# A change to a kernel

A Trainium2 kernel in Tile. Each change is traced through the code before it is run; then its result is given, and at the end why.

## The inputs

From the reference program:

~~~python
D_MODEL = 1024
BATCH = 1
SEQ = 1024
DEPTH = 1
DEC_BATCH = 8
DEC_SEQ = 1
PAST_LEN = 8192
PAGE_SIZE = 128
N_META = 16
D_MIX = D_MODEL
HG_WIDTH = D_MIX // 2
HG_HEAD_DIM = 128
HG_HEADS = HG_WIDTH // HG_HEAD_DIM
HG_CHUNK = 64
SSM_WIDTH = D_MIX - HG_WIDTH
SSM_HEAD_DIM = 64
SSM_HEADS = SSM_WIDTH // SSM_HEAD_DIM
SSM_GROUPS = 2
SSM_STATE = 128
SSM_CHUNK = 128
CONV_WIDTH = 4
CONV_DIM = SSM_WIDTH + 2 * SSM_GROUPS * SSM_STATE
D_FF = 2816
D_IN_PROJ = 4 * HG_WIDTH + SSM_WIDTH + CONV_DIM + SSM_HEADS
SPLITS = (HG_WIDTH, 2 * HG_WIDTH, 3 * HG_WIDTH, 4 * HG_WIDTH,
          4 * HG_WIDTH + SSM_WIDTH, 4 * HG_WIDTH + SSM_WIDTH + CONV_DIM)
EPS = 1e-6
kernel_name = 'hymba_hgrn2_mamba2_macaron_step'
_drawn_inputs = setup_inputs
def setup_inputs(seed: int = 0) -> dict:
    key = jax.random.key(seed)
    ks = jax.random.split(key, 32)
    f32 = jnp.float32
    def nrm(k, shape, scale):
        return scale * jax.random.normal(k, shape, f32)
    L = DEPTH
    dt0 = jnp.exp(jax.random.uniform(ks[20], (L, SSM_HEADS), f32, math.log(1e-3), math.log(1e-1)))
    return {
        'x_prompt': nrm(ks[0], (BATCH, SEQ, D_MODEL), 1.0),
        'x_sample': nrm(ks[1], (DEC_BATCH, DEC_SEQ, D_MODEL), 1.0),
        'state_hgrn': nrm(ks[2], (L, DEC_BATCH, HG_HEADS, HG_HEAD_DIM, HG_HEAD_DIM), 0.3),
        'state_ssm': nrm(ks[3], (L, DEC_BATCH, SSM_HEADS, SSM_HEAD_DIM, SSM_STATE), 0.1),
        'state_conv': nrm(ks[4], (L, DEC_BATCH, CONV_WIDTH - 1, CONV_DIM), 1.0),
        'meta_tokens': nrm(ks[5], (N_META, D_MODEL), 1.0),
        'lb_logits': nrm(ks[6], (L + 1, HG_WIDTH), 0.5),
        'norm_ffn1': 1.0 + nrm(ks[7], (L, D_MODEL), 0.02),
        'w_ffn1_gate': nrm(ks[8], (L, D_MODEL, D_FF), D_MODEL ** -0.5),
        'w_ffn1_up': nrm(ks[9], (L, D_MODEL, D_FF), D_MODEL ** -0.5),
        'w_ffn1_down': nrm(ks[10], (L, D_FF, D_MODEL), D_FF ** -0.5),
        'norm_mix': 1.0 + nrm(ks[11], (L, D_MODEL), 0.02),
        'w_in': nrm(ks[12], (L, D_MODEL, D_IN_PROJ), D_MODEL ** -0.5),
        'hg_norm': 1.0 + nrm(ks[13], (L, HG_WIDTH), 0.02),
        'conv_w': nrm(ks[14], (L, CONV_WIDTH, CONV_DIM), CONV_WIDTH ** -0.5),
        'conv_b': nrm(ks[15], (L, CONV_DIM), 0.01),
        'dt_bias': dt0 + jnp.log(-jnp.expm1(-dt0)),
        'a_log': jnp.log(jax.random.uniform(ks[21], (L, SSM_HEADS), f32, 1.0, 16.0)),
        'd_skip': 1.0 + nrm(ks[16], (L, SSM_HEADS), 0.1),
        'ssm_norm': 1.0 + nrm(ks[17], (L, SSM_WIDTH), 0.02),
        'w_out': nrm(ks[18], (L, D_MIX, D_MODEL), D_MIX ** -0.5),
        'norm_ffn2': 1.0 + nrm(ks[19], (L, D_MODEL), 0.02),
        'w_ffn2_gate': nrm(ks[22], (L, D_MODEL, D_FF), D_MODEL ** -0.5),
        'w_ffn2_up': nrm(ks[23], (L, D_MODEL, D_FF), D_MODEL ** -0.5),
        'w_ffn2_down': nrm(ks[24], (L, D_FF, D_MODEL), D_FF ** -0.5),
        'norm_final': 1.0 + nrm(ks[25], (D_MODEL,), 0.02),
    }
def setup_inputs(seed=0):
    import zlib
    import numpy as np
    out = dict(_drawn_inputs(seed))
    spreads = {}
    factors = {'norm_ffn1': 4.262,
     'hg_norm': 8.0,
     'conv_b': 4.043,
     'ssm_norm': 5.452,
     'norm_ffn2': 8.0,
     'norm_final': 2.804}
    for name, (base, spread) in spreads.items():
        noise = np.random.default_rng([zlib.crc32(name.encode()), seed]).standard_normal(out[name].shape)
        drawn = base * np.exp(spread * noise) if base else spread * noise
        out[name] = __import__('jax').numpy.asarray(drawn.astype(out[name].dtype))
    for name, factor in factors.items():
        out[name] = (out[name] * factor).astype(out[name].dtype)
    return out
~~~

## The kernel

This version passes the check below. Parts that the changes do not touch are left out, as marked.

~~~python
import math
from contextlib import ExitStack
import concourse.bass as bass
import concourse.tile as tile
from concourse import mybir
from concourse.masks import make_identity
from concourse._compat import with_exitstack
F32 = mybir.dt.float32
F32R = mybir.dt.float32r
U8 = mybir.dt.uint8
AF = mybir.ActivationFunctionType
ALU = mybir.AluOpType
PSUM = bass.MemoryType.PSUM
DRAM = bass.MemoryType.DRAM
P = 128
D = 1024
KT = D // P
NM = 16
SEQ = 1024
TP = NM + SEQ
NS = 8
T = TP + NS
DFF = 2816
EPS = 1e-6
Q = T // 4
CHUNKS = [(0, 350), (350, 350), (700, 348)]
CW = 350
SW = 1056
# ... lines 29 to 34 left out
class Pack:
    def __init__(self, K, tag="s"):
        self.K = K
        self.tag = tag
        self.left = 0
    def tile(self, shape, dt=F32):
        n = 1
        for s in shape[1:]:
            n *= s
        if n > self.left:
            self.cur = self.K.slot(self.tag)
            self.left = SW
        t = self.cur[: shape[0], SW - self.left : SW - self.left + n]
        self.left -= n
        if len(shape) == 3:
            t = t.rearrange("p (a b) -> p a b", a=shape[1])
        elif len(shape) == 4:
            t = t.rearrange("p (a b c) -> p a b c", a=shape[1], b=shape[2])
        return t
class Core:
    def __init__(self, ctx, tc):
        self.nc = tc.nc
        self.tc = tc
        ent = ctx.enter_context
        self.const = ent(tc.tile_pool(name="const", bufs=1))
# ... lines 60 to 70 stand in the diff
    def slot(self, tag, w=SW, dt=F32):
        t = self.big.tile([P, SW], dt, tag=tag, name=self.uid(tag), bufs=SLOTS[tag])
        return t[:, :w]
    def t(self, w=CW):
        t = self.tmp.tile([P, 2 * Q], F32, tag="t", name=self.uid("t"), bufs=9)
        return t[:, :w]
# ... lines 77 to 84 stand in the diff
        return Pack(self, tag)
    def ws(self, dt=F32R):
        return self.wsp.tile([P, 1024], dt, tag="ws", name=self.uid("ws"))
    def weights(self, ap):
        n, c = 512 // ap.shape[-1], ap.shape[-1]
        out = []
        for part in [ap[:, b] for b in range(ap.shape[1])] if len(ap.shape) == 4 else [ap[:, k : k + n] for k in range(0, ap.shape[1], n)]:
            raw = self.raw()
            self.nc.sync.dma_start(raw.rearrange("p (k c) -> p k c", k=n), part)
            out.append(self.split_w(raw))
        return [[t[:, 512 * i + k * c : 512 * i + k * c + c] for t in out for k in range(n)] for i in range(2)]
    def split_w(self, raw, t=None):
        t = self.ws() if t is None else t
        w = raw.shape[1]
        self.split(raw, t[:, :w], t[:, 512 : 512 + w])
        return t
    def split(self, src, hi, lo):
        self.nc.scalar.copy(hi, src)
        self.nc.vector.tensor_sub(lo, src, hi.bitcast(F32))
    def mm3(self, ps, whi, wlo, xhi, xlo, first, last, more=False):
        mm = self.nc.tensor.matmul
        mm(ps, whi, xhi, start=first, stop=False, skip_group_check=more)
        mm(ps, whi, xlo, start=False, stop=False, skip_group_check=more)
        mm(ps, wlo, xhi, start=False, stop=last, skip_group_check=more)
    def rstd(self, out, ps, w, after=None):
        nc = self.nc
        if after is not None:
            with self.tc.issue_after(after.ins):
# ... lines 113 to 117 left out
        nc.scalar.activation(q, ps, AF.Ln, bias=self.eps)
        nc.scalar.activation(r, q, AF.Exp, scale=-0.5, bias=self.lna)
        nc.vector.scalar_tensor_tensor(q, r, -1.0, r, ALU.mult, ALU.mult)
        nc.vector.scalar_tensor_tensor(q, ps, EPS, q, ALU.add, ALU.mult)
        nc.vector.scalar_tensor_tensor(out, q, 3.0 * 2.0 ** (-2.0 / 3.0), r, ALU.add, ALU.mult)
def rstd_wide(K, v, r, after):
    nc = K.nc
    with K.tc.issue_after(after.ins):
        ld = nc.scalar.preload_act_table_set("natural_log_exp_and_others")
    with K.tc.issue_after(ld.ins):
        parts = [(v[:, s : s + T // 2], r[:, s : s + T // 2]) for s in (0, T // 2)]
        for vp, rp in parts:
            nc.scalar.activation(rp, vp, AF.Ln)
        for vp, rp in parts:
            nc.scalar.activation(rp, rp, AF.Exp, scale=-0.5, bias=K.lna)
        nc.vector.tensor_mul(v, v, r)
        nc.vector.scalar_tensor_tensor(v, v, -1.0, r, ALU.mult, ALU.mult)
        nc.vector.scalar_tensor_tensor(r, v, 3.0 * 2.0 ** (-2.0 / 3.0), r, ALU.add, ALU.mult)
class Norm:
    def __init__(self, K, h):
        self.K, self.h = K, h
        self.rt = {}
        self.sq = {}
    def r(self, q):
        return self.rt[q // 2][:, (q % 2) * Q : (q % 2) * Q + Q]
    def add(self, k, q):
        K = self.K
        hs = self.h[k][:, q * Q : q * Q + Q]
        if k == 0:
            self.sq[q] = K.t(Q)
            self.an = K.nc.scalar.activation(self.sq[q], hs, AF.Square)
        else:
            t = K.t(Q)
            self.an = K.nc.scalar.activation(t, hs, AF.Square)
            K.nc.gpsimd.tensor_add(self.sq[q], self.sq[q], t)
    def end(self, q, table=True):
        K = self.K
        if q % 2 == 0:
            self.rt[q // 2] = K.t(2 * Q)
        ps = K.psm()
        K.nc.tensor.matmul(ps[:, :Q], K.ones[D], self.sq[q], start=True, stop=True)
        K.rstd(self.r(q), ps[:, :Q], Q, self.an if table else None)
def new_x(K):
    K.xhi, K.xlo = ([K.slot("u", T, F32R) for k in range(KT)] for i in range(2))
def plain_x(K, norm, wcol, q):
    cs = slice(q * Q, q * Q + Q)
    xn = {}
    def job(k):
        if k < KT:
            xn[k] = K.t(Q)
            K.nc.vector.scalar_tensor_tensor(xn[k], norm.h[k][:, cs], wcol[:, k : k + 1], norm.r(q), ALU.mult, ALU.mult)
            K.nc.scalar.copy(K.xhi[k][:, cs], xn[k])
        if k > 0:
            K.nc.vector.tensor_sub(K.xlo[k - 1][:, cs], xn[k - 1], K.xhi[k - 1][:, cs].bitcast(F32))
    return [lambda k=k: job(k) for k in range(KT + 1)]
ORDER = (1, 6, 2, 5, 7, 3, 4)
class Blocks:
    def __init__(self, K, half):
        self.K, self.half = K, half
        self.b, self.op = {}, {}
    def scaled(self, norm, wcol):
        for p, k0, n in ((1, 0, 0), (7, 0, 1), (2, 4, 0), (3, 4, 1)):
            q = 2 * self.half + n
            self.b[p] = self.K.slot("u", T)
            for k in range(4):
                self.K.nc.vector.scalar_tensor_tensor(self.b[p][:, k * Q : k * Q + Q], norm.h[k0 + k][:, q * Q : q * Q + Q], wcol[:, k0 + k : k0 + k + 1], norm.r(q), ALU.mult, ALU.mult)
    def sums(self):
        K, b = self.K, self.b
        nc = K.nc
        for p, x, y in ((5, 7, 1), (6, 3, 5), (7, 3, 7), (4, 2, 6)):
            if p not in b:
                b[p] = K.slot("u", T)
            nc.vector.tensor_sub(b[p], b[x], b[y])
    def split(self, p):
        K = self.K
        self.op[p] = K.slot("u", T, F32R), K.slot("u", T, F32R)
        K.split(self.b[p], *self.op[p])
def proj(K, wh, wl, evac, chunks=(0, 1, 2)):
    for c in chunks:
        c0, w = CHUNKS[c]
        ps = K.psum()[:, :w]
        for k in range(KT):
            K.mm3(ps, wh[k], wl[k], K.xhi[k][:, c0 : c0 + w], K.xlo[k][:, c0 : c0 + w], k == 0, k == KT - 1)
        evac(c0, w, ps)
def proj_first(K, units):
    for c in range(3):
        for wh, wl, evac in units:
            proj(K, wh, wl, evac, (c,))
class Steps:
    def __init__(self):
        self.steps = []
        self.at = {}
    def before(self, i, fn):
        self.at.setdefault(max(i, 0), []).append(fn)
    def add(self, mm, post=None):
        self.steps.append((mm, post))
    def run(self):
        for i, (mm, post) in enumerate(self.steps):
            for fn in self.at.pop(i, ()):
                fn()
            mm()
            if post:
                post()
# ... lines 221 to 405 stand in the diff
    nc = K.nc
    cst = K.const
    K.ident = cst.tile([P, P], F32, name="ident")
    make_identity(nc, K.ident)
    K.ones = {}
    for n in (1, D):
        K.ones[n] = cst.tile([P, P], F32, name=f"ones{n}")
        nc.vector.memset(K.ones[n], 1.0 / n)
    K.eps = cst.tile([P, 1], F32, name="eps")
    nc.vector.memset(K.eps, EPS)
    K.lna = cst.tile([P, 1], F32, name="lna")
    nc.vector.memset(K.lna, -math.log(2.0) / 3.0)
def parameters(K, a):
# ... lines 419 to 427 left out
    ps = K.psm()
    nc.tensor.transpose(ps[:, :n], prm[:n, :], K.ident[:n, :n])
    K.col = K.const.tile([P, n], F32, name="col")
    nc.vector.tensor_copy(K.col, ps[:, :n])
    K.pc = {name: K.col[:, o : o + r] for name, (o, r) in off.items()}
def constants_mix(K, a):
    nc = K.nc
    cst = K.const
    K.st = K.pack()
    K.tri = cst.tile([P, P], F32, name="tri")
    nc.gpsimd.affine_select(K.tri, K.ones[1], pattern=[[1, P]], compare_op=ALU.is_ge, fill=0.0, base=0, channel_multiplier=-1)
    K.mid = cst.tile([P, P], U8, name="mid")
    nc.gpsimd.tensor_copy(K.mid, K.ident)
    K.mask = {}
    for m in LEVELS[:5]:
        nb = 64 // m
        f = K.sml.tile([P, 64], F32, tag="mf", name=K.uid("mf"))
        fv = f.rearrange("p (b i) -> p b i", i=m)
        on = K.ones[1][:, :64].rearrange("p (b i) -> p b i", i=m)
        nc.gpsimd.affine_select(fv, on, pattern=[[-2 * m, nb], [0, m]], compare_op=ALU.is_ge, fill=0.0, base=0, channel_multiplier=1)
# ... lines 448 to 450 left out
        K.mask[m] = u
    l0, l1 = K.pc["lb_logits"][:, 0:4], K.pc["lb_logits"][:, 4:8]
    e = K.st.tile([P, 12])
# ... lines 454 to 459 left out
    K.lb = cst.tile([P, 4], F32, name="lb")
    K.oml = cst.tile([P, 4], F32, name="oml")
    nc.vector.tensor_mul(K.lb, e[:, 0:4], e[:, 8:12])
    nc.vector.tensor_scalar(K.oml, K.lb, -1.0, 1.0, ALU.mult, ALU.add)
    K.dtb = K.st.tile([P, 8])
    nc.sync.dma_start(K.dtb, a["dt_bias"].to_broadcast([P, 8]))
    K.an = K.st.tile([P, 8])
# ... lines 467 to 469 left out
    K.dcol = K.st.tile([P, 4])
    for hf in range(2):
        nc.sync.dma_start(K.dcol[64 * hf : 64 * hf + 64, :], a["d_skip"].rearrange("l (j f) -> f l j", f=2)[hf].to_broadcast([64, 4]))
    K.sel16 = cst.tile([16, 8], F32, name="sel16")
    s2 = K.sml.tile([16, 8], F32, tag="s2", name="s2", bufs=1)
# ... lines 475 to 477 left out
def token_rows(i, meta, prompt, sample):
    if i == 0:
        return [(0, NM, meta), (NM, P - NM, prompt[0 : P - NM, :])] if meta is not None else [(NM, P - NM, prompt[0 : P - NM, :])]
# ... lines 481 to 484 left out
class Input:
    def __init__(self, K, a, wcol, ops):
        self.K, self.wcol, self.ops = K, wcol, ops
        nc = K.nc
        meta, prompt, sample = a["meta_tokens"], a["x_prompt"][0], a["x_sample"].rearrange("b s d -> (b s) d")
        self.x, self.xs, self.n = [], {}, []
        for i in range(9):
            xt = K.slot("s" if i < 8 else "u", w=D)
            n = 0
            for r0, nr, src in token_rows(i, meta, prompt, sample):
                (nc.scalar if i % 2 else nc.sync).dma_start(xt[r0 : r0 + nr], src)
                n = r0 + nr
            self.x.append(xt)
            self.n.append(n)
        self.st = K.sml.tile([P, 3, 9], F32, tag="st0", name="st0", bufs=1)
        nc.vector.memset(self.st, 1.0)
        self.d = K.dram.tile([D, T], F32, name="xT")
    def norm(self, tiles):
        nc = self.K.nc
        for i in tiles:
            n = self.n[i]
            self.xs[i] = self.K.slot("u", w=D)
# ... lines 507 to 513 left out
    def place(self, i):
        K = self.K
        nc = K.nc
        n = self.n[i]
        for b in range(2):
# ... lines 519 to 522 left out
            for q in range(4):
                c0, c1 = max(P * i, q * Q), min(P * i + n, q * Q + Q)
                if c0 < c1:
# ... lines 526 to 528 left out
                    dst = blk[p].rearrange("p (k t) -> p k t", k=4)[:, :, c0 - q * Q : c1 - q * Q]
# ... lines 530 to 532 left out
        K = self.K
# ... lines 534 to 551 left out
def ssm_project(K, a, o):
# ... lines 553 to 563 left out
        ps = K.psum()
# ... lines 565 to 570 left out
    ps = K.psm()
# ... lines 572 to 575 left out
    K.xs = []
    def unit(k):
        rt = K.slot("u", w=T + 3)
        nc.gpsimd.memset(rt[:, 0:3], 0.0)
        left = [3]
# ... lines 581 to 604 left out
    proj_first(K, [unit(k) for k in range(3)])
# ... lines 606 to 610 left out
def ssm_decay(K, dtT):
    nc = K.nc
    ps = K.psm()
# ... lines 614 to 616 left out
    st = K.st
    def small(name):
        return st.tile([P, 80])
    K.dt = small("dt")
# ... lines 621 to 643 left out
    K.da = da
# ... lines 645 to 649 left out
    K.cum = small("cum")
# ... lines 651 to 653 left out
    last = small("last")
    nc.vector.tensor_copy(last[:, 0:72], pc_[:, 128:200])
    K.wdec = small("wdec")
# ... lines 657 to 660 left out
    K.ecl = small("ecl")
# ... lines 662 to 666 left out
    K.cumd = K.dram.tile([72, P], F32, name="cumd")
    nc.sync.dma_start(K.cumd, ct)
def ssm_scan(K, a, o):
    nc = K.nc
    st = K.st
# ... lines 672 to 675 left out
    for c, (t0, n) in enumerate(CT):
# ... lines 677 to 681 left out
        cs = slice(t0, t0 + n)
# ... lines 683 to 706 left out
        py = K.psm()
# ... lines 708 to 721 left out
        ps = K.psm()
# ... lines 723 to 737 left out
    K.y = xs
def ssm_samples(K, a, o):
# ... lines 740 to 746 left out
    st = K.pack()
# ... lines 748 to 795 left out
        def ev(c0, w, ps, y=K.y[i]):
# ... lines 797 to 803 left out
def ssm_norm(K, g, tag):
# ... lines 805 to 810 left out
    for c0, w in CHUNKS:
        cs = slice(c0, c0 + w)
        ps = K.psm()[:, :w]
# ... lines 814 to 819 left out
def hgrn_project(K, a, hd, which, jobs=3):
# ... lines 821 to 830 left out
        nc.scalar.activation(k, ps, AF.Sigmoid, scale=-1.0)
# ... lines 832 to 839 left out
    def load(x):
        ahead.append(K.weights(wv[:, :, cols[x] + hd * P : cols[x] + hd * P + P]))
# ... lines 842 to 853 left out
def hgrn_scan(K, a, o, hd, u):
# ... lines 855 to 857 left out
        return K.sml.tile([r, w], F32, tag=tag, name=K.uid(tag), bufs=1)
# ... lines 859 to 861 left out
    for half in range(2):
        ps = K.psm()
# ... lines 864 to 867 left out
    ps = K.psm()
# ... lines 869 to 874 left out
    qs = small("qs", P, 24)
    for i, src in enumerate((q, f, kg)):
# ... lines 877 to 886 left out
    for half in range(2):
        ps = K.psm()
        for i in range(4):
            cs = slice(512 * half + P * i, 512 * half + P * (i + 1))
# ... lines 891 to 895 left out
    for li, m in enumerate(LEVELS):
        nb = 64 // m
        w = TP if m < 16 else 1024
        ps = K.psm()
# ... lines 900 to 923 left out
        fn = fp.tile([P, n])
# ... lines 925 to 930 left out
    for half in range(2):
        ps = K.psm()
# ... lines 933 to 936 left out
    ps = K.psm()
# ... lines 938 to 941 left out
    for part in range(3):
        pu = K.psm()
        cc = range(4 * part, min(4 * part + 4, NC))
        for c in cc:
            i = c - 4 * part
            lk, lv = (kt[:, P * c : P * c + P], vt[:, P * c : P * c + P]) if c < 8 else (kt8, vt8)
            nc.tensor.matmul(pu[:, i * P : (i + 1) * P], lk, lv, start=True, stop=True)
        for c in cc:
            i = c - 4 * part
            dst = ss[:, c] if c < 8 else s9
            if c == 0:
                nc.vector.tensor_copy(dst, pu[:, 0:P])
            else:
                fc = fe[:, c : c + 1] if c < 8 else f16[:, 64:65]
                nc.vector.scalar_tensor_tensor(dst, ss[:, c - 1], fc, pu[:, i * P : (i + 1) * P], ALU.mult, ALU.add)
    nc.sync.dma_start(o["hgrn_prompt"][0, 0, hd], s9)
    pieces = []
    for half in range(2):
        po = K.psm()
        for i in range(4):
            c = 4 * half + i
# ... lines 963 to 966 left out
        pieces.append((po, 512 * half, 512))
    po8 = K.psm()
    nc.tensor.matmul(po8[:, 0:16], vt8, p8, start=True, stop=False)
    nc.tensor.matmul(po8[:, 0:16], ss[:, 7], qf[:, 1024:TP], start=False, stop=True)
    def samples(b0):
        sb = K.raw().rearrange("p (b v) -> p b v", b=4)
        vb = K.raw().rearrange("p (b v) -> p b v", b=4)
        nc.sync.dma_start(sb, a["state_hgrn"][0, b0 : b0 + 4, hd].rearrange("b k v -> k b v"))
        nc.sync.dma_start(vb, vd[b0 : b0 + 4].partition_broadcast(P))
        nc.gpsimd.tensor_mul(sb, sb, qs[:, 8 + b0 : 12 + b0, None].broadcast_to([P, 4, P]))
        nc.gpsimd.tensor_mul(vb, vb, qs[:, 16 + b0 : 20 + b0, None].broadcast_to([P, 4, P]))
        nc.gpsimd.tensor_add(sb, sb, vb)
        for i in range(4):
            b = b0 + i
            nc.tensor.matmul(po8[:, 16 + b : 17 + b], sb[:, i], qs[:, b : b + 1], start=True, stop=True)
        nc.sync.dma_start(o["hgrn_sample"][0, b0 : b0 + 4, hd].rearrange("b k v -> k b v"), sb)
    K.jobs += [lambda: samples(0), lambda: samples(4)]
    pieces.append((po8, 1024, 24))
    return pieces
def hgrn_out(K, hd, pieces, g, tag):
    nc = K.nc
    v, r = K.slot(tag, w=T), K.slot(tag, w=T)
    for ps, c0, w in pieces:
        cs = slice(c0, c0 + w)
        nc.scalar.activation(v[:, cs], ps[:, :w], AF.Square)
        nc.vector.scalar_tensor_tensor(g[:, cs], ps[:, :w], K.pc["hg_norm"][:, hd : hd + 1], g[:, cs], ALU.mult, ALU.mult)
    for ps, c0, w in pieces:
        cs = slice(c0, c0 + w)
        pr = K.psm()
        nc.tensor.matmul(pr[:, :w], K.ones[1], v[:, cs], start=True, stop=True)
        an = nc.scalar.activation(v[:, cs], pr[:, :w], AF.Identity, scale=1.0 / P, bias=K.eps)
    rstd_wide(K, v, r, an)
    nc.vector.tensor_mul(g, g, r)
def out_proj(K, a, h, part, ops, half, after=None):
    wv = a["w_out"][0].rearrange("(b s k p) c -> s p b k c", p=P, s=2, b=2)[part]
    for u in range(4):
        wh, wl = K.weights(wv[:, :, :, u * 256 : (u + 1) * 256])
        for ot in (2 * u, 2 * u + 1):
            os_ = slice((ot % 2) * P, (ot % 2) * P + P)
            for q in (2 * half, 2 * half + 1):
                cs = slice(q * Q, q * Q + Q)
                ps = K.psum()[:, :Q]
                for k in range(4):
                    hi, lo = ops[k]
                    K.mm3(ps, wh[k][:, os_], wl[k][:, os_], hi[:, cs], lo[:, cs], k == 0, k == 3)
                K.nc.vector.tensor_add(h[ot][:, cs], h[ot][:, cs], ps)
                if after:
                    after(ot, q)
def final(K, a, o, h, nf, yt, i):
    nc = K.nc
    t0, n = P * i, min(P, T - P * i)
    pss = []
    st = K.sml.tile([P, 4], F32, tag="ssq", name=K.uid("ssq"))
    for b in range(2):
        ps = K.psm()
        for k in range(4):
            nc.tensor.transpose(ps[:n, k * P : (k + 1) * P], h[4 * b + k][:, t0 : t0 + n], K.ident)
        nc.scalar.activation(yt[:n, 512 * b : 512 * b + 512], ps[:n], AF.Square, accum_out=st[:n, b : b + 1])
        pss.append(ps)
    nc.vector.tensor_add(st[:n, 0:1], st[:n, 0:1], st[:n, 1:2])
    token_rstd(K, st[:n, 0:1], st[:n, 2:3], st[:n, 3:4])
    for b in range(2):
        qs = slice(512 * b, 512 * b + 512)
        nc.vector.scalar_tensor_tensor(yt[:n, qs], pss[b][:n], st[:n, 2:3], nf[:n, qs], ALU.mult, ALU.mult)
    for r0, nr, dst in token_rows(i, None, o["y_prompt"][0], o["y_sample"].rearrange("b s d -> (b s) d")):
        nc.sync.dma_start(dst, yt[r0 : r0 + nr])
@with_exitstack
def body(ctx, tc, a, o):
    nc = tc.nc
    K = Core(ctx, tc)
    constants(K, a)
    parameters(K, a)
    wn1, wnm, wn2 = K.pc["norm_ffn1"], K.pc["norm_mix"], K.pc["norm_ffn2"]
    hsp = K.dram.tile([D, T], F32, name="hspill")
    ops = [Blocks(K, i) for i in range(2)]
    x = Input(K, a, wn1, ops)
    for tiles in (range(5), range(5, 9)):
        x.norm(tiles)
        for i in tiles:
            x.place(i)
# ... lines 1047 to 1057 stand in the diff
            jobs.extend(plain_x(K, nm, wnm, q))
        jobs = []
        def some(n):
# ... lines 1061 to 1074 stand in the diff
    def spill(i, t):
        nc.sync.dma_start(md[i * P : (i + 1) * P, :], t)
    ssm_project(K, a, o)
    K.jobs = ssm_samples(K, a, o)
    ssm_scan(K, a, o)
    nc.sync.dma_start(o["conv_sample"][0, :, 0:2, :], a["state_conv"][0, :, 1:3, :])
    kept = []
    for hd in range(NH):
        u = hgrn_project(K, a, hd, "qfv")
        pieces = hgrn_scan(K, a, o, hd, u)
        if hd == 0:
            ssm_gate(K, a, 0)
            ssm_norm(K, 0, "s")
            for i in range(2):
                spill(2 + i, K.y[i])
        u.update(hgrn_project(K, a, hd, "g"))
        hgrn_out(K, hd, pieces, u["g"], "s" if hd < 3 else "u")
        if hd < 2:
            spill(hd, u["g"])
        else:
            kept.append(u["g"])
    ssm_gate(K, a, 1)
    kept += K.y[2:]
    opa = [(K.xhi[i], K.xlo[i]) for i in range(4)]
    for c0, w in CHUNKS:
        cs = slice(c0, c0 + w)
        for i, (hi, lo) in enumerate(opa):
            t = K.t(w)
            nc.sync.dma_start(t, md[i * P : (i + 1) * P, cs])
            K.split(t, hi[:, cs], lo[:, cs])
    ssm_norm(K, 1, "u")
    h = []
    for k in range(KT):
        t = K.slot("s", T)
        nc.sync.dma_start(t, hsp[k * P : (k + 1) * P, :])
        h.append(t)
    out_proj(K, a, h, 0, opa, 0)
    opb = []
    for t in kept:
        hi, lo = K.slot("u", T, F32R), K.slot("u", T, F32R)
# ... lines 1115 to 1124 stand in the diff
            nf2.end(q)
            if q == 1:
                keep2(0)
    out_proj(K, a, h, 1, opb, 0, after2)
    out_proj(K, a, h, 0, opa, 1)
    out_proj(K, a, h, 1, opb, 1, after2)
    ops2 = [Blocks(K, i) for i in range(2)]
    def blocks2(half):
        if half:
# ... lines 1134 to 1151 stand in the diff
    "a_log", "d_skip", "ssm_norm", "w_out", "norm_ffn2", "w_ffn2_gate", "w_ffn2_up", "w_ffn2_down", "norm_final",
]
_OUTS = [
    ("y_prompt", (1, SEQ, D)),
    ("y_sample", (NS, 1, D)),
    ("hgrn_prompt", (1, 1, NH, P, P)),
    ("ssm_prompt", (1, 1, 8, 64, P)),
    ("conv_prompt", (1, 1, 3, D)),
    ("hgrn_sample", (1, NS, NH, P, P)),
    ("ssm_sample", (1, NS, 8, 64, P)),
    ("conv_sample", (1, NS, 3, D)),
]
def kernel(**inputs):
    import numpy as _np
# ... lines 1166 to 1174 left out
    for i, (name, shape) in enumerate(_OUTS):
# ... lines 1176 to 1180 left out
~~~

## The check

Each version is built for the chip and then run in the instruction-level simulator with its race detector on. The run must end, and the outputs must be finite and agree with the reference within bounds. A version can fail by a data race, a semaphore race, a deadlock, NaN or inf, wrong values, a read of memory that it has not written, or a refusal by the build. The simulator fills memory that was never written with NaN and refuses most reads of bytes that still belong to an earlier tile. Tile gives a tile its slot at its first write; tiles of one tag take their slots in the order in which the code first writes them, while other ready work may be reordered; a deadlock over slots is found when the kernel is built.

## Change 1, to the kernel above

~~~diff
--- before.py
+++ after.py
@@ -60,11 +60,12 @@
         self.wsp = ent(tc.tile_pool(name="wsp", bufs=6))
         self.tmp = ent(tc.tile_pool(name="tmp", bufs=2))
         self.sml = ent(tc.tile_pool(name="sml", bufs=2))
-        self.acc = ent(tc.tile_pool(name="acc", bufs=4, space=PSUM))
+        self.acc = ent(tc.tile_pool(name="acc", bufs=2, space=PSUM))
         self.mis = ent(tc.tile_pool(name="mis", bufs=4, space=PSUM))
         self.dram = ent(tc.tile_pool(name="dr", bufs=1, space=DRAM))
         self.big = ent(tc.tile_pool(name="big", bufs=1))
         self.n = 0
+        self.half = None
     def uid(self, s):
         self.n += 1
         return f"{s}_{self.n}"
@@ -77,8 +78,14 @@
     def raw(self, w=512):
         t = self.tmp.tile([P, 512], F32, tag="r", name=self.uid("r"), bufs=8)
         return t[:, :w]
+    def psum2(self):
+        return self.acc.tile([P, 2, 512], F32, tag="acc", name=self.uid("acc"))
     def psum(self):
-        return self.acc.tile([P, 512], F32, tag="acc", name=self.uid("acc"))
+        if self.half is None:
+            self.half = self.psum2()
+            return self.half[:, 0]
+        t, self.half = self.half, None
+        return t[:, 1]
     def psm(self):
         return self.mis.tile([P, 512], F32, tag="mis", name=self.uid("mis"))
     def pack(self, tag="s"):
@@ -221,185 +228,260 @@
         for i in sorted(self.at):
             for fn in self.at[i]:
                 fn()
-def pair(K, S, wg, wu, f, ops, first=None):
-    nc = K.nc
-    fs = slice(f * P, f * P + P)
-    s0 = len(S.steps)
-    w, raw, ps, tm, gu, hid = {}, {}, {}, {}, {}, []
-    def load(p, src, k0):
-        raw[p] = K.raw()
-        nc.sync.dma_start(raw[p].rearrange("p (k c) -> p k c", k=4), src[:, k0 : k0 + 4, fs])
+def left(K, S, s0, srcs, n, at, spare=None):
+    nc = K.nc
+    raw, w = {}, {}
+    def load(p, src):
+        raw[p] = K.raw(n * P)
+        nc.sync.dma_start(raw[p].rearrange("p (k c) -> p k c", k=n), src)
     def sum_(p, x, y, op):
         if p not in raw:
-            raw[p] = K.raw()
+            raw[p] = K.raw(n * P)
         nc.vector.tensor_tensor(raw[p], raw[x], raw[y], op)
-    def split(p):
-        w[p] = K.split_w(raw[p])
-    loads = [lambda: load(1, wg, 0), lambda: load(7, wu, 0), lambda: load(4, wu, 4), lambda: load(2, wg, 4)]
+    def split(i, p):
+        w[p] = K.split_w(raw[p], spare() if spare and i == 6 else None)
+    loads = [lambda p=p, src=src: load(p, src) for p, src in zip((1, 7, 4, 2), srcs)]
     sums = [
         lambda: sum_(5, 7, 4, ALU.add),
         lambda: sum_(6, 5, 1, ALU.subtract),
         lambda: sum_(7, 1, 7, ALU.subtract),
         lambda: sum_(3, 2, 6, ALU.subtract),
     ]
-    if first:
-        order, blocks, between = first
-        for fn in loads:
+    splits = [lambda i=i, p=p: split(i, p) for i, p in enumerate(ORDER)]
+    if at:
+        for fns, ds in zip((loads, sums, splits), at):
+            for fn, d in zip(fns, ds):
+                S.before(s0 + d, fn)
+        return w
+    return w, loads, sums, splits
+LEADS = (-10, -10, -9, -9), (-7, -7, -6, -5), [2 * i - 4 for i in range(7)]
+def product(K, ps, w, op, n, first, last):
+    for k in range(n):
+        ks = slice(k * Q, k * Q + Q)
+        wh, wl = (w[:, o + k * P : o + k * P + P] for o in (0, 512))
+        K.mm3(ps, wh, wl, op[0][:, ks], op[1][:, ks], first and k == 0, last and k == n - 1, not first)
+class Unit:
+    def __init__(self, K, w, ops, n, post):
+        self.K, self.w, self.ops, self.n, self.post = K, w, ops, n, post
+        self.ps = {}
+    def bank(self, p, cs, mis):
+        b = {2: 1, 3: 5, 4: 7}.get(p, p)
+        if (b, cs) not in self.ps:
+            K = self.K
+            if len(cs) == 2:
+                self.ps[b, cs] = K.psum2()[:, :, :Q]
+            else:
+                self.ps[b, cs] = (K.psm() if mis and b == 7 else K.psum())[:, None, :Q]
+        return self.ps[b, cs]
+    def step(self, S, p, c, cs, mis=False):
+        def mm():
+            new = p in (1, 6, 5, 7)
+            b = self.bank(p, cs, mis)
+            product(self.K, b[:, cs.index(c)], self.w[p], self.ops[c][p], self.n, new, True)
+        S.add(mm, (lambda: self.post(p, slice(cs[0], cs[-1] + 1), self.bank(p, cs, mis))) if c == cs[-1] else None)
+    def both(self, S):
+        for p in ORDER:
+            for c in range(2):
+                self.step(S, p, c, (0, 1))
+def halves(t):
+    return t.rearrange("p (c t) -> p c t", c=2)
+def pair(K, S, wg, wu, f, ops, hid, first=None):
+    nc = K.nc
+    fs = slice(f * P, f * P + P)
+    s0 = len(S.steps)
+    tm = {}
+    srcs = [wg[:, 0:4, fs], wu[:, 0:4, fs], wu[:, 4:8, fs], wg[:, 4:8, fs]]
+    def temp(n, cs):
+        if n not in tm:
+            tm[n] = halves(K.t(2 * Q))
+        return tm[n][:, cs]
+    def post(p, cs, b):
+        if p == 1:
+            nc.scalar.copy(temp("z", cs), b)
+        elif p == 6:
+            nc.vector.tensor_add(temp("v", cs), b, temp("z", cs))
+        elif p == 2:
+            nc.scalar.activation(temp("g0", cs), b, AF.Silu)
+        elif p == 5:
+            nc.vector.tensor_add(temp("x", cs), b, temp("v", cs))
+        elif p == 7:
+            nc.vector.tensor_add(temp("u1", cs), b, temp("x", cs))
+        elif p == 3:
+            nc.vector.tensor_add(temp("g1", cs), b, temp("v", cs))
+            nc.scalar.activation(temp("g1", cs), temp("g1", cs), AF.Silu)
+        else:
+            nc.vector.tensor_add(temp("u0", cs), b, temp("v", cs))
+            if "h" not in tm:
+                tm["h"] = True
+                hid.append(K.slot("s", T))
+            for n in range(2):
+                nc.vector.tensor_mul(halves(hid[0][:, n * 2 * Q : n * 2 * Q + 2 * Q])[:, cs], temp(f"g{n}", cs), temp(f"u{n}", cs))
+    if not first:
+        w = left(K, S, s0, srcs, 4, LEADS if f > 1 else (*LEADS[:2], [2 * i - 3 for i in range(7)]))
+        Unit(K, w, [o.op for o in ops], 4, post).both(S)
+        return
+    w, loads, sums, splits = left(K, S, s0, srcs, 4, None)
+    order, blocks, between = first
+    for fn in loads:
+        fn()
+    def weights():
+        for fn in sums + splits[:6]:
             fn()
-        def weights():
-            for fn in sums:
-                fn()
-            for p in ORDER[:6]:
-                split(p)
-        if order == "w":
-            weights()
-        blocks(0)
-        ops[0].sums()
-        for p in ORDER[:2] if order == "w" else ORDER:
-            ops[0].split(p)
-        if order == "x":
-            weights()
+    if order == "w":
+        weights()
+    blocks(0)
+    ops[0].sums()
+    for p in ORDER[:2] if order == "w" else ORDER:
+        ops[0].split(p)
+    if order == "x":
+        weights()
+    else:
+        for i, p in enumerate(ORDER[2:]):
+            S.before(s0 + i, lambda p=p: ops[0].split(p))
+    S.before(s0 + 4, lambda: blocks(1))
+    S.before(s0 + 4, ops[1].sums)
+    S.before(s0 + 6, between)
+    for i, p in enumerate(ORDER):
+        S.before(s0 + 6 + max(0, i - 1), lambda p=p: ops[1].split(p))
+    S.before(s0 + 9, splits[6])
+    unit = Unit(K, w, [o.op for o in ops], 4, post)
+    for ps_ in (ORDER[:6], ORDER[6:]):
+        for c in range(2):
+            for p in ps_:
+                unit.step(S, p, c, (c,), True)
+class Hidden:
+    GROUPS = (3, 4, 4)
+    def __init__(self, K):
+        self.K = K
+        self.d = {}
+        for g, n in enumerate(self.GROUPS):
+            for p in ORDER:
+                self.d[g, p] = K.dram.tile([P, 4, n, Q], F32, name=K.uid("hd"))
+        self.of = [(g, i) for g, n in enumerate(self.GROUPS) for i in range(n)]
+        self.n = 0
+    def jobs(self, S, i, hid, e0, e1):
+        K = self.K
+        nc = K.nc
+        g, j = self.of[i]
+        t, b = {}, {}
+        last = i == len(self.of) - 1
+        def block(n):
+            return hid[n // 2][0][:, n % 2 * 2 * Q : n % 2 * 2 * Q + 2 * Q]
+        def val(p):
+            return b[p] if p in b else block({1: 0, 12: 1, 2: 2, 3: 3}[p])
+        def sub(p, x, y):
+            s = {5: 0, 6: 0, 7: 1, 4: 1}[p]
+            if s not in t:
+                t[s] = K.slot("s", T)
+            o = (p in (6, 4)) * 2 * Q
+            b[p] = t[s][:, o : o + 2 * Q]
+            nc.vector.tensor_sub(b[p], val(x), val(y))
+        def split(p, w):
+            self.n += 1
+            st = K.slot("s" if last or self.n % 5 in (0, 2, 4) else "u", T, F32R)
+            hi, lo = st[:, : 2 * Q], st[:, 2 * Q :]
+            K.split(val(p), hi, lo)
+            S.before(w, lambda: nc.sync.dma_start(self.d[g, p][:, :, j, :], st.bitcast(F32).rearrange("p (a t) -> p a t", a=4)))
+        def at(i, fn, *args):
+            S.before(i, lambda: fn(*args))
+        at(e0 + 1, sub, 5, 12, 1)
+        for k, p in ((3, 1), (5, 5)):
+            at(e0 + k, split, p, e0 + k + 2)
+        ks = range(1, 9) if last else range(1, 17, 2)
+        for k, (fn, *args) in zip(ks, ((sub, 6, 3, 5), (split, 2), (sub, 7, 3, 12), (split, 3), (split, 6), (sub, 4, 2, 6), (split, 7), (split, 4))):
+            at(e1 + k, fn, *args, *((e1 + k + 2,) if fn is split else ()))
+    def load(self, S, g, s0, lead, tags):
+        K = self.K
+        n = self.GROUPS[g]
+        ops = [{}, {}]
+        def get(p, c, tag):
+            ops[c][p] = []
+            for part in range(2):
+                t = K.slot(tag, n * Q, F32R)
+                K.nc.sync.dma_start(t.bitcast(F32), self.d[g, p][:, 2 * part + c].rearrange("p n t -> p (n t)"))
+                ops[c][p].append(t)
+        for i, (p, c) in enumerate((p, c) for p in ORDER for c in range(2)):
+            S.before(s0 + i - min(lead, 13 + i if tags[i] == "u" else 99), lambda p=p, c=c, i=i: get(p, c, tags[i]))
+        return ops
+def down(K, S, wdv, n, f0, j, ops, src, dst=None, h=None, then=None):
+    nc = K.nc
+    s0 = len(S.steps)
+    srcs = [wdv[:, f0 + i : f0 + 2 * n : 2, (2 * j + o) * P : (2 * j + o) * P + P] for i, o in ((0, 0), (0, 1), (1, 1), (1, 0))]
+    last = h is not None and j == KT // 2 - 1
+    tm, hs = {}, []
+    def load_h():
+        for o in (2 * j, 2 * j + 1):
+            t = K.slot("u" if f0 == 0 and j == 0 else "s", T)
+            nc.sync.dma_start(t, src(o))
+            hs.append(t.rearrange("p (c n t) -> p c n t", c=2, n=2))
+            if h is not None:
+                h.append(t)
+    def store_h():
+        for i, t in enumerate(hs):
+            nc.sync.dma_start(dst(2 * j + i), t.rearrange("p c n t -> p (c n t)"))
+    def temp(n, cs):
+        if n not in tm:
+            tm[n] = halves(K.t(2 * Q))
+        return tm[n][:, cs]
+    def post(p, cs, b):
+        h11, h12, h21, h22 = (hs[i][:, cs, k] for i in range(2) for k in range(2))
+        def acc(t):
+            nc.vector.scalar_tensor_tensor(t, b, 0.5, t, ALU.mult, ALU.add)
+        if p == 1:
+            nc.scalar.activation(temp("z", cs), b, AF.Identity, scale=0.5)
+        elif p == 6:
+            nc.vector.scalar_tensor_tensor(temp("v", cs), b, 0.5, temp("z", cs), ALU.mult, ALU.add)
+        elif p == 2:
+            acc(h11)
+            v = temp("v", cs)
+            nc.vector.tensor_add(h12, h12, v)
+            nc.vector.tensor_add(hs[1][:, cs], hs[1][:, cs], v[:, :, None, :].broadcast_to([P, cs.stop - cs.start, 2, Q]))
         else:
-            for i, p in enumerate(ORDER[2:]):
-                S.before(s0 + i, lambda p=p: ops[0].split(p))
-        S.before(s0 + 4, lambda: blocks(1))
-        S.before(s0 + 4, ops[1].sums)
-        S.before(s0 + 6, between)
-        for i, p in enumerate(ORDER):
-            S.before(s0 + 6 + max(0, i - 1), lambda p=p: ops[1].split(p))
-        S.before(s0 + 9, lambda: split(4))
+            acc({5: h22, 7: h22, 3: h12, 4: h21}[p])
+        if p == 4 and then:
+            then(2 * j, cs)
+    S.before(s0 - 4, load_h)
+    if last:
+        at = [-12, -12, -11, -11], (-9, -9, -8, -7), [-6, -5, -4, -3, -2, 0, 2]
     else:
-        for fn, d in zip(loads, (-10, -10, -9, -9)):
-            S.before(s0 + d, fn)
-        for fn, d in zip(sums, (-7, -7, -6, -5)):
-            S.before(s0 + d, fn)
-        for i, p in enumerate(ORDER):
-            S.before(s0 + 2 * i - (4 if f > 1 else 3), lambda p=p: split(p))
-    def product(p, c):
-        if p in (1, 6, 5, 7):
-            ps[p, c] = K.psum()[:, :Q]
-        more = p in (2, 3, 4)
-        if more:
-            ps[p, c] = ps[{2: 1, 3: 5, 4: 7}[p], c]
-        wp = w[p]
-        hi, lo = ops[c].op[p]
-        for k in range(4):
-            K.mm3(ps[p, c], wp[:, k * P : k * P + P], wp[:, 512 + k * P : 512 + k * P + P], hi[:, k * Q : k * Q + Q], lo[:, k * Q : k * Q + Q], not more and k == 0, k == 3, more)
-    def temp(n, c):
-        if n not in tm:
-            tm[n] = K.t(2 * Q)
-        return tm[n][:, c * Q : c * Q + Q]
-    def out(i, q):
-        if (i, q // 2) not in gu:
-            gu[i, q // 2] = K.t(2 * Q)
-        return gu[i, q // 2][:, (q % 2) * Q : (q % 2) * Q + Q]
-    def post(p, c):
-        b = ps[p, c]
-        if p == 1:
-            nc.scalar.copy(temp("z", c), b)
-        elif p == 6:
-            nc.vector.tensor_add(temp("v", c), b, temp("z", c))
-        elif p == 2:
-            nc.scalar.activation(out(0, 2 * c), b, AF.Silu)
-        elif p == 5:
-            nc.vector.tensor_add(temp("x", c), b, temp("v", c))
-        elif p == 7:
-            nc.vector.tensor_add(out(1, 2 * c + 1), b, temp("x", c))
-        elif p == 3:
-            g = out(0, 2 * c + 1)
-            nc.vector.tensor_add(g, b, temp("v", c))
-            nc.scalar.activation(g, g, AF.Silu)
-        else:
-            nc.vector.tensor_add(out(1, 2 * c), b, temp("v", c))
-            cs = slice(2 * c * Q, 2 * c * Q + 2 * Q)
-            if c == 0:
-                hid.extend(K.slot("s" if f % 5 else "u", T, F32R) for i in range(2))
-            g, u = gu[0, c], gu[1, c]
-            nc.vector.tensor_mul(g, g, u)
-            K.split(g, hid[0][:, cs], hid[1][:, cs])
-    for p, c in [(p, c) for ps_ in (ORDER[:6], ORDER[6:]) for c in range(2) for p in ps_] if first else [(p, c) for p in ORDER for c in range(2)]:
-        S.add(lambda p=p, c=c: product(p, c), lambda p=p, c=c: post(p, c))
-    return hid
-def down(K, S, wdv, hids, f0, src, hd, last=None):
-    nc = K.nc
-    n = len(hids)
-    s0 = len(S.steps)
-    raw, w, hs = {}, {}, {}
-    def load(o):
-        raw[o] = K.raw(n * P)
-        nc.sync.dma_start(raw[o].rearrange("p (f c) -> p f c", f=n), wdv[:, f0 : f0 + n, o * P : o * P + P])
-    def split(o):
-        w[o] = K.split_w(raw[o], K.slot("u", 1024, F32R) if last is not None and o >= 4 else None)
-    def load_h(o, half):
-        if last is None:
-            hs[o, half] = K.t(2 * Q)
-        else:
-            if o == len(last):
-                last.append(K.slot("u", T))
-            hs[o, half] = last[o][:, half * 2 * Q : half * 2 * Q + 2 * Q]
-        nc.sync.dma_start(hs[o, half], src(o, half))
-    def chunk(o, q, ps):
-        for i, (hi, lo) in enumerate(hids):
-            ws = w[o]
-            qs = slice(q * Q, q * Q + Q)
-            K.mm3(ps, ws[:, i * P : i * P + P], ws[:, 512 + i * P : 512 + i * P + P], hi[:, qs], lo[:, qs], i == 0, i == n - 1)
-    def evac(o, q, ps):
-        t = hs[o, q // 2][:, (q % 2) * Q : (q % 2) * Q + Q]
-        nc.vector.scalar_tensor_tensor(t, ps, 0.5, t, ALU.mult, ALU.add)
-        if last is None and q % 2:
-            nc.sync.dma_start(hd[o][q // 2], hs[o, q // 2])
-    def add(o, q, then=None):
-        box = []
-        def mm():
-            box.append(K.psm()[:, :Q])
-            chunk(o, q, box[0])
-        def post():
-            evac(o, q, box[0])
-            if then:
-                then(o, q)
-        S.add(mm, post)
-    if last is None:
-        lead = 4 if n > 2 else 8
-        for o in range(KT):
-            for half in range(2):
-                S.before(s0 + 4 * o + 2 * half - lead - 2, lambda o=o, half=half: load_h(o, half))
-            S.before(s0 + 4 * o - 2 * lead, lambda o=o: load(o))
-            S.before(s0 + 4 * o - lead, lambda o=o: split(o))
-            for q in range(4):
-                add(o, q)
-        return None
-    for o in range(KT):
-        S.before(s0 + o - 9, lambda o=o: load(o))
-        S.before(s0 + o - 4, lambda o=o: split(o))
-        for half in range(2):
-            S.before(s0 + o - 2 + 8 * half, lambda o=o, half=half: load_h(o, half))
-    return add
+        at = LEADS
+    w = left(K, S, s0, srcs, n, at, (lambda: K.slot("u", 1024, F32R)) if last else None)
+    unit = Unit(K, w, ops, n, post)
+    if last:
+        for c in range(2):
+            for p in ORDER:
+                unit.step(S, p, c, (c,))
+    else:
+        unit.both(S)
+    if dst:
+        S.before(len(S.steps) + 2, store_h)
 def ffn(K, wg, wu, wd, ops, src, first, after):
     NF = DFF // P
     wgv = wg.rearrange("(k p) c -> p k c", p=P)
     wuv = wu.rearrange("(k p) c -> p k c", p=P)
     wdv = wd.rearrange("(f p) c -> p f c", p=P)
     E = mybir.EngineType
-    hd = [[K.dram.tile([P, 2 * Q], F32, name=K.uid("hd")) for half in range(2)] for o in range(KT)]
-    def kept(o, half):
-        return hd[o][half]
+    hd = [K.dram.tile([P, T], F32, name=K.uid("hd")) for o in range(KT)]
     with K.tc.manual_schedule(engines={E.PE, E.DVE, E.Activation, E.SP}):
         S = Steps()
-        hids, f0, due = [], 0, []
-        for f in range(NF):
-            hids.append(pair(K, S, wgv, wuv, f, ops, first if f == 0 else None))
-            if due:
-                hs, g0 = due.pop()
-                down(K, S, wdv, hs, g0, kept if g0 else src, hd)
-            if f % 4 == 2 and f < NF - 1:
-                due.append((hids, f0))
-                hids, f0 = [], f + 1
+        hidden = Hidden(K)
+        for i in range(NF // 2):
+            hid, e = [], []
+            for f in (2 * i, 2 * i + 1):
+                hid.append([])
+                pair(K, S, wgv, wuv, f, ops, hid[-1], first if f == 0 else None)
+                e.append(len(S.steps))
+            hidden.jobs(S, i, hid, *e)
         h = []
-        add = down(K, S, wdv, hids, f0, kept, hd, h)
-        then = after(S, h)
-        for q in range(4):
-            for o in range(KT):
-                add(o, q, then)
+        f0 = 0
+        for g, n in enumerate(Hidden.GROUPS):
+            s0 = len(S.steps)
+            end = g == len(Hidden.GROUPS) - 1
+            gops = hidden.load(S, g, s0, (13, 14, 16)[g], ["u"] * 12 + ["s" if g == 1 else "u"] * 2)
+            then = after(S, h, s0 + 14 * 3 + 7, s0 + 14 * 4) if end else None
+            for j in range(KT // 2):
+                down(K, S, wdv, n, f0, j, gops, (lambda o: hd[o]) if g else src, None if end else lambda o: hd[o], h if end else None, then)
+            f0 += 2 * n
         S.run()
     return h
 def constants(K, a):
@@ -1047,11 +1129,10 @@
     def keep1():
         for i in range(9):
             x.keep(i)
-    def from1(o, half):
-        return x.d[o * P : (o + 1) * P, half * 2 * Q : half * 2 * Q + 2 * Q]
-    def after1(S, h):
+    def from1(o):
+        return x.d[o * P : (o + 1) * P, :]
+    def after1(S, h, e0, e1):
         nm = Norm(K, h)
-        last = len(S.steps) + 4 * KT
         def x_mix(q):
             if q == 0:
                 new_x(K)
@@ -1061,14 +1142,26 @@
             for _ in range(n):
                 if jobs:
                     jobs.pop(0)()
-        for q in range(4):
-            e = len(S.steps) + (q + 1) * KT
-            S.before(e + 2 if q < 3 else last, lambda q=q: nm.end(q))
-            S.before(e + 4 if q < 3 else last, lambda q=q: x_mix(q))
-            for i in range(4, 12):
-                S.before(e + i if q < 3 else last, lambda: some(2))
-        S.before(last, lambda: [nc.sync.dma_start(hsp[k * P : (k + 1) * P, :], h[k]) for k in range(KT)])
-        return nm.add
+        def spill(half):
+            cs = slice(half * 2 * Q, half * 2 * Q + 2 * Q)
+            for k in range(KT):
+                nc.sync.dma_start(hsp[k * P : (k + 1) * P, cs], h[k][:, cs])
+        for q in range(2):
+            S.before(e0 + 2, lambda q=q: nm.end(q))
+            S.before(e0 + 3, lambda q=q: x_mix(q))
+        S.before(e0 + 3, lambda: spill(0))
+        for i in range(3, 7):
+            S.before(e0 + i, lambda: some(3))
+        for q in (2, 3):
+            S.before(e1, lambda q=q: nm.end(q))
+            S.before(e1, lambda q=q: x_mix(q))
+        S.before(e1, lambda: some(99))
+        S.before(e1, lambda: spill(1))
+        def then(k, cs):
+            for q in range(2 * cs.start, 2 * cs.stop):
+                nm.add(k, q)
+                nm.add(k + 1, q)
+        return then
     ffn(K, a["w_ffn1_gate"][0], a["w_ffn1_up"][0], a["w_ffn1_down"][0], ops, from1, ("w", lambda half: None, keep1), after1)
     constants_mix(K, a)
     md = K.dram.tile([D // 2, T], F32, name="mspill")
@@ -1115,10 +1208,11 @@
         K.split(t, hi, lo)
         opb.append((hi, lo))
     nf2 = Norm(K, h)
-    hd2 = [[K.dram.tile([P, 2 * Q], F32, name=K.uid("hd")) for half in range(2)] for k in range(KT)]
+    hd2 = [K.dram.tile([P, T], F32, name=K.uid("hd")) for k in range(KT)]
     def keep2(half):
         for k in range(KT):
-            nc.sync.dma_start(hd2[k][half], h[k][:, half * 2 * Q : half * 2 * Q + 2 * Q])
+            cs = slice(half * 2 * Q, half * 2 * Q + 2 * Q)
+            nc.sync.dma_start(hd2[k][:, cs], h[k][:, cs])
     def after2(k, q):
         nf2.add(k, q)
         if k == KT - 1 and q < 2:
@@ -1134,18 +1228,16 @@
             nf2.end(2)
             nf2.end(3)
         ops2[half].scaled(nf2, wn2)
-    def after3(S, h):
-        n0 = len(S.steps)
+    def after3(S, h, e0, e1):
         nf = []
         def norm_w():
             nf.append(K.slot("u", D))
             nc.sync.dma_start(nf[0], a["norm_final"][None, :].to_broadcast([P, D]))
-        S.before(n0, norm_w)
-        for q, tiles in enumerate(((0, 1), (2, 3), (4, 5), (6, 7, 8))):
-            for j, i in enumerate(tiles):
-                S.before(n0 + KT * q + KT + 2 + 3 * j if q < 3 else n0 + 4 * KT, lambda i=i: final(K, a, o, h, nf[0], K.slot("u", D), i))
+        S.before(e0, norm_w)
+        for i in range(9):
+            S.before(e0 + 2 + i if i < 4 else e1, lambda i=i: final(K, a, o, h, nf[0], K.slot("u", D), i))
         return None
-    ffn(K, a["w_ffn2_gate"][0], a["w_ffn2_up"][0], a["w_ffn2_down"][0], ops2, lambda o, half: hd2[o][half], ("x", blocks2, lambda: keep2(1)), after3)
+    ffn(K, a["w_ffn2_gate"][0], a["w_ffn2_up"][0], a["w_ffn2_down"][0], ops2, lambda o: hd2[o], ("x", blocks2, lambda: keep2(1)), after3)
 _INS = [
     "x_prompt", "x_sample", "state_hgrn", "state_ssm", "state_conv", "meta_tokens", "lb_logits", "norm_ffn1",
     "w_ffn1_gate", "w_ffn1_up", "w_ffn1_down", "norm_mix", "w_in", "hg_norm", "conv_w", "conv_b", "dt_bias",
~~~

### Trace

1. The hunks, in order.
- `Core`: pool `acc` goes from four one-bank tiles to two tiles `[P, 2, 512]`. `psum2` is new, and `psum` hands out halves through `self.half`.
- `pair` is rebuilt from `left`, `product` and `Unit`. It writes one `hid` tile (tag "s") per `f`.
- `Hidden` is new: DRAM tiles `d[g, p]`, store jobs, and loads into "u" and "s" slots.
- `down` becomes a seven-product unit (tags "r", "ws", "t", "s", "u").
- `ffn`: 11 pairs of `f`, groups (3, 4, 4), DRAM `hd[o]` of `[P, T]`.
- `from1`, `after1`, `hd2`, `keep2`, `after3`: whole-row sources and hooks at `e0`, `e1`.

2. PSUM space. A `[P, 2, 512]` F32 tile is 4 KiB, two banks. Two of them plus four `mis` banks make eight, the number the Trainium skill's PSUM page gives. Each matmul writes `b[:, cs.index(c)]`, 258 columns in one bank, so no output crosses a bank.

3. Accumulation flags. `first and k == 0` starts p = 1, 6, 5, 7; p = 2, 3, 4 run with `first` False in banks 1, 5, 7. A start clears its 2 KiB bank only (PSUM page), and c = 0 and c = 1 lie in separate banks. Between start and continuation of bank 1, products 6 write other banks. Sums survive.

4. Do two `acc` slots suffice in `both`? Order 1, 6, 2, 5, 7, 3, 4. Tile A = bank 1, B = bank 6. Product 2 returns to A. Bank 5 takes B's slot after post(6), and bank 7 takes A's after post(2). The next unit's 1 follows post(3), its 6 follows post(4). Each wait is on earlier work.

5. First pair, single chunks. c = 0: banks 1, 6, 5 through `psum`, 7 through `psm`. c = 1 the same. Six halves: A0 A1 B0, B1 C0 C1; C replaces A after product 2 and post(6). The two `mis` tiles for 7 live until `ORDER[6:]`, leaving two of four for `psm`. `half` returns to None if it began None.

6. Can `half` begin ffn2 non-None? A leftover would shift the six calls and leave a half-used tile open until the last `down`, so `both` would have one slot, and 6 would wait for 1, whose product 2 comes after it. Counts: `proj` takes three per unit, `out_proj` 16 per call, 64 in all. With eight convolution units, four gates and sixteen hgrn projections the `proj` calls are even. The `ps = K.psum()` in `ssm_project` has its loop at left-out lines; its count is not visible. This stays open as the chief doubt. The last `down` takes 4 × 2 = 8 halves, even.

7. Algebra of `down`. `srcs` gives p = 1, 7, 4, 2 = (i, o) (0,0), (0,1), (1,1), (1,0), matching `pair` (gate k0, up k0, up k4, gate k4). Hidden blocks: 5 = 12 − 1, 6 = 3 − 5, 7 = 3 − 12, 4 = 2 − 6, as in `Blocks.sums`. Outputs: h11 += ½(P1+P2); v = ½(P1+P6) goes to h12, h21, h22; h22 += ½P5 and ½P7; h12 += ½(P5+P3); h21 += ½(P7+P4). These equal the four forms in `pair`. Correct.

8. Layout. `pair` writes `hid` at n·2Q + c·Q, so `block(n)` holds c = 0, 1 for token quarter 2c + n. `st` is hi c0, hi c1, lo c0, lo c1; the load reads `2 * part + c`. `h` is viewed `(c n t)`, quarter 2c + n. They agree. Weight slices `f0 + i : f0 + 2 * n : 2` give n entries; f0 = 0, 6, 14, end 22.

9. Who writes before the reads? `d[g, p][:, :, j, :]` is filled for every j in the group by jobs. The last pair's jobs run at e1+1 to e1+8 with stores two later, and belong to g = 2, loaded only after about 100 more steps. `hd[o]` is stored at its unit's end + 2, and group g+1 loads it about 40 steps later. `src` for g = 0 is `x.d` or `hd2`, the latter written by `keep2`. All are Tile DRAM tiles, so DMA order comes from tracked waits, which the Trainium skill's DMA page requires.

10. Raw and weight rings. Last unit: loads at −12, −11; the previous unit's splits at 2i − 18 relative to this start. At −9 the previous p = 3, 4 plus new 1, 7, 4, 2, 5, 6 make 8; at −7, previous p = 4 plus seven make 8. `r` has 8. `ws`: at −3 two old plus four new, at −2 one old plus five, at 0 six; the seventh goes to a "u" slot. `ws` has 6. Fits.

11. Ring "t", nine tiles. `pair` has at most seven names live. In ffn1's last unit at e0+2: sq 0–3, v, `rt[0]` and, if the left-out `rstd` scratch is two tiles, eight. Afterwards sq 0 and 1 fall away. At e1, z and v are finished. It fits on that reading.

12. "u" slots. Operands hold 14 × 2 = 28. Load i is hooked at `s0 + i - min(lead, 13 + i)`; with lead 13 each pair is asked for one step after the previous unit's same product freed two slots. With leads 14 and 16, SP asks early and waits for PE steps whose weights were already requested at −10 and −9 of the previous unit. Later weight loads sit behind SP's wait, but the awaited steps do not depend on them. `SLOTS` is left out; 28 operands plus two `h` tiles need 30.

13. "s" slots. g = 1 holds four operand tiles and two to four `h` tiles; g = 2 starts with four old operands, two old and two new `h`, then eight `h`. The maximum is eight, and the body already keeps eight `h` tiles of tag "s" in `out_proj`. Hidden jobs hold `hid`, two sums and transient splits, each released through a store queued two steps later.

14. `new_x` at e0+3 wants 16 "u": 14 freed by c = 0, about six by c = 1's first steps, minus one spare weight. Enough. `final` for i < 4 reads tokens up to 511; c = 0 covers 516. The rest run at e1, after all steps.

15. Operand legality. DMA moves F32 to F32 through `bitcast`, so no cast falls on an HWDGE queue; stored bits are the rounded hi and lo. GpSimd only adds SBUF squares. VectorE posts have one PSUM input each. Broadcast `v[:, :, None, :]` has three free dims. Whether the builder accepts F32R matmul operands filled by a bitcast DMA is not something the Trainium skill says.

16. Weighing. Products, layouts, DRAM hand-overs and the visible rings close, several exactly at their limit, as if sized by count. Open points are the parity of `psum` before ffn2 (a deadlock if odd) and the unseen slot table. The riskiest new access is the operand load in `Hidden.load`; it is closed by `s0 + i - min(lead, 13 + i ...)` and the tracked DRAM tile. No printed line forces a fault, so a pass is forecast.

Verdict before the run: it passes the check (chance of passing: 69 in 100).

### Result

The version deadlocked.

~~~text
DeadlockException: Deadlock detected!
Tile acc_2070_15183 (needed by I-15184, InstMatmult from kernel.py::113) is waiting for a slot of tag 'acc' of pool 'acc' (bufs=2); all of that tag's slots are held by acc_2056_15063, acc_2066_15151.
If the tiles on a line above must be live at the same time, raise bufs= for their tag or give some of them another tag.
  line 1269, in kernel: with _tile.TileContext(nc) as tc:
~~~

## Trying a fix

Step 6 found it. By name order, acc_2056 is bank 5, chunk 1, of the second `ffn`'s first pair, with its other half unused; acc_2066 is the next pair's bank 1, and acc_2070 its bank 6. The second `ffn` must begin with `K.half` None.

~~~diff
--- before.py
+++ after.py
@@ -458,4 +458,5 @@
 def ffn(K, wg, wu, wd, ops, src, first, after):
     NF = DFF // P
+    K.half = None
     wgv = wg.rearrange("(k p) c -> p k c", p=P)
     wuv = wu.rearrange("(k p) c -> p k c", p=P)
~~~

With `K.half` None, the six `psum` calls of the first pair fill three tiles, so none stays half open and later pairs get both slots; the last `down` takes eight halves. The dropped half belongs to a tile whose other half is already used, so that tile is released as usual. The risk is a second fault hidden behind the deadlock: the "u" slots at the end of the second `ffn`, or values, neither yet exercised. Chance of passing: 70 in 100.

The patched version passed the check.

The run confirms that a half left open before the second `ffn` caused the deadlock. It shows no further fault in the check; the patched version was not run on a chip. The patch cures the fault and gives up only an unused half. A reset in `psum2` would cover any other switch from halves to whole tiles. That a half was open follows from the reset having changed the outcome; which call left it open is inferred, since some calls lie in left-out lines.

## Why change 1 failed

The rule comes from the message: a first write waits while all slots of 'acc' (bufs=2) are held, and a tile holds its slot until its last use. With one slot held by an open half, `both` has one left, while `ORDER` puts product 2, whose evacuation is the last use of bank 1, after product 6. Before the change each `psum` call took a tile of its own from four, so no half could stay open.

On a chip. The build stops while the instructions are being ordered, so no program exists and nothing reaches a chip.

On a chip. The build stops while the instructions are being ordered, so no program exists and nothing reaches a chip.

The trace in hindsight. The forecast was wrong. Step 6 described the mechanism exactly, "leave a half-used tile open until the last `down`", then left the parity open, and step 16 called a pass. Step 4 ("Each wait is on earlier work") assumed both slots were free.

As step 6 counts them, 28 `proj` calls make 84 and `out_proj` makes 64, all even. Among the printed lines the rest are `ssm_norm`, three halves in each of two calls, also even, and `ps = K.psum()` in `ssm_project`, indented as if in a loop. The lines around it are not printed, but T = 1048 exceeds two banks of 512 columns, and `CHUNKS`, the split that `proj` uses, has three entries, so an odd count was the likelier one. The patched version agrees: had `K.half` been None at each `ffn`, the new line would change nothing. A half that no printed line clears before ffn2 should have weighed more than an unseen even count.

Steps 2 and 14 also take a quarter as 258 columns: `Q = T // 4` is 262, so c = 0 covers 524 tokens, and neither conclusion changes. Step 12's 30 "u" slots and step 11's nine "t" tiles are not contradicted by the passing run.

To carry over. Where a change makes one allocator hand out halves of a tile and another take whole tiles from the same tag, count the half calls up to each switch. A half left open holds its slot until its last use, however far off.
